# A change to a kernel

A Trainium2 kernel in raw Bass for eight cores. Each change is traced through the code before it is run; then its result is given, and at the end why.

## The inputs

From the reference program:

~~~python
D_MODEL = 1024
BATCH = 1
SEQ = 1024
DEPTH = 2
CHUNK = 64
N_EVEN = (DEPTH + 1) // 2
N_ODD = DEPTH // 2
D_FF = 4 * D_MODEL
RMS_EPS = 1e-6
RET_WIDTH = D_MODEL // 2
RET_HEADS = 4
RET_HEAD_DIM = RET_WIDTH // RET_HEADS
RET_ROPE_BASE = 10000.0
GN_EPS = 1e-5
POOL_WIDTH = D_MODEL - RET_WIDTH
POOL_WINDOWS = (2, 4, 8, 16)
POOL_GROUPS = len(POOL_WINDOWS)
POOL_GROUP_DIM = POOL_WIDTH // POOL_GROUPS
AB_IN_WIDTH = 4 * RET_WIDTH + POOL_WIDTH
AB_OUT_WIDTH = RET_WIDTH + POOL_WIDTH
ATT_HEADS = 16
ATT_HEAD_DIM = D_MODEL // ATT_HEADS
LEFT_CHUNKS = 8
BAND = (LEFT_CHUNKS + 1) * CHUNK
REL_CLIP = 128
N_REL = 2 * REL_CLIP + 1
NEG_INF = -1e30
kernel_name = "hybrid_retention_pool_chunkattn_trunk"
_drawn_inputs = setup_inputs
def setup_inputs(seed: int = 0) -> dict:
    key = jax.random.key(seed)
    ks = jax.random.split(key, 16)
    f32 = jnp.float32
    def nrm(k, shape, scale):
        return jax.random.normal(k, shape, f32) * scale
    return {
        "x": nrm(ks[0], (BATCH, SEQ, D_MODEL), 1.0),
        "mix_norm": 1.0 + nrm(ks[1], (DEPTH, D_MODEL), 0.05),
        "ffn_norm": 1.0 + nrm(ks[2], (DEPTH, D_MODEL), 0.05),
        "w_ffn_in": nrm(ks[3], (DEPTH, D_MODEL, D_FF), D_MODEL ** -0.5),
        "w_ffn_out": nrm(ks[4], (DEPTH, D_FF, D_MODEL), D_FF ** -0.5),
        "ab_w_in": nrm(ks[5], (N_EVEN, D_MODEL, AB_IN_WIDTH), D_MODEL ** -0.5),
        "ab_gn_gain": 1.0 + nrm(ks[6], (N_EVEN, RET_WIDTH), 0.05),
        "ab_w_pool": nrm(ks[7], (N_EVEN, POOL_GROUPS, POOL_GROUP_DIM, POOL_GROUP_DIM), POOL_GROUP_DIM ** -0.5),
        "ab_pool_scale": 1.0 + nrm(ks[8], (N_EVEN, POOL_WIDTH), 0.1),
        "ab_w_out": nrm(ks[9], (N_EVEN, AB_OUT_WIDTH, D_MODEL), AB_OUT_WIDTH ** -0.5),
        "c_w_qkv": nrm(ks[10], (N_ODD, D_MODEL, 3 * D_MODEL), D_MODEL ** -0.5),
        "c_rel_bias": nrm(ks[11], (N_ODD, ATT_HEADS, N_REL), 0.5),
        "c_w_out": nrm(ks[12], (N_ODD, D_MODEL, D_MODEL), D_MODEL ** -0.5),
        "final_norm": 1.0 + nrm(ks[13], (D_MODEL,), 0.05),
    }
def setup_inputs(seed=0):
    import zlib
    import numpy as np
    out = dict(_drawn_inputs(seed))
    spreads = {}
    factors = {'ab_gn_gain': 2.897, 'c_rel_bias': 2.669}
    for name, (base, spread) in spreads.items():
        noise = np.random.default_rng([zlib.crc32(name.encode()), seed]).standard_normal(out[name].shape)
        drawn = base * np.exp(spread * noise) if base else spread * noise
        out[name] = __import__('jax').numpy.asarray(drawn.astype(out[name].dtype))
    for name, factor in factors.items():
        out[name] = (out[name] * factor).astype(out[name].dtype)
    return out
~~~

## The kernel

This version passes the check below. Parts that the changes do not touch are left out, as marked.

~~~python
from contextlib import ExitStack
import concourse.bass as bass
from concourse import mybir
CORES = 8
P = 128
D = 1024
S = 1024
KT = D // P
OWN = S // CORES
CHUNK = 64
BACK = 8 * CHUNK
WIN = BACK + OWN
PRE = S - WIN
WB, PB = WIN // P, PRE // P
HW = WIN // 2
BANK = 512
RET_HEADS = 4
POOL_WINDOWS = (16, 8, 4, 2)
GROUPS = len(POOL_WINDOWS)
HALO = max(POOL_WINDOWS)
EDGE = max(POOL_WINDOWS)
FB = 4
PAIRS = 8
DH = 64
TURNED = ((3, (0, 1)), (5, (2, 3)), (6, (4, 5)), (7, (6,)), (None, (7,)))
TURNED_IN = {g: i for i, (g, _) in enumerate(TURNED)}
OUT1 = [(j, half) for j in range(KT // 2 - 2) for half in (0, 1)] + [
    (j, half) for half in (0, 1) for j in (KT // 2 - 2, KT // 2 - 1)]
RMS_EPS = 1e-6
GN_EPS = 1e-5
MASKED = -1e30
RET_TURN = 5
WARM_UP = 14
KB = PB + WB - 1
U_V0 = 0
U_K0 = U_V0 + KT // 2
U_HEAD = U_K0 + RET_HEADS
# ... lines 38 to 40 left out
U_VQ = U_K1 + 1
# ... lines 42 to 45 left out
N_UNITS = U_BACK1 + KT * FB
RAW, SPARE, IN_X, IN_G, ONCE = 4, 2, 4, 2, 4
U_SPARE, U_IN_X, U_IN_G = U_VQ + 4, U_K1B + 4, U_OUT1 + 6
SLOTS, IN_G_SLOTS, MORE_SLOTS = 3, 2, 4
U_IN_G_SLOTS, U_KEYS_SLOT, U_MORE_SLOTS = U_OUT1 + 2, U_IN1 + 2, U_IN1 + 3
PARTS = ((0, BANK), (BANK, BANK // 2), (BANK + BANK // 2, BANK // 2))
LAST_PARTS = ((0,), (1, 2))
Y_CUT = 384
AHEAD = 5
IN1 = [(j, p) for js in ((0, 1), *((j,) for j in range(2, 2 * FB))) for ps in ((0, 1), (2, 3)) for j in js for p in ps]
IN1_END = [max(n for n, (i, _) in enumerate(IN1) if i == j) for j in range(2 * FB)]
HIDDEN_TURN, HIDDEN_HI = 4, 5
C_K0 = 0
C_HEAD = C_K0 + RET_HEADS
# ... lines 60 to 62 left out
PAIRS_FB = KT // 2
PRODUCTS = 7 * PAIRS_FB
SUMS = ("M5", "M7", "M6", "M3")
MINUS = ("M6", "M7", "M4")
HALF_SLOTS = 2 * SLOTS
EARLY = HALF_SLOTS - 1
def product_order():
    order = []
    for j in range(PAIRS_FB - 1):
        order += [(j, "M1"), (j, "M5"), (j, "M2")] + [(j - 1, "M4")] * (j > 0) + [(j, "M6"), (j, "M3"), (j, "M7")]
    j = PAIRS_FB - 1
    return order + [(j, "M1"), (j, "M5"), (j - 1, "M4"), (j, "M6"), (j, "M2"), (j, "M7"), (j, "M3"), (j, "M4")]
ORDER = product_order()
AT = {jm: x for x, jm in enumerate(ORDER)}
T_ID = 0
T_GN = T_ID + P
T_PS = T_GN + RET_HEADS
T_CNT = T_PS + GROUPS
T_KD = T_CNT + GROUPS * WB * EDGE
T_ALL = T_KD + RET_HEADS * KB
F32 = mybir.dt.float32
F32R = mybir.dt.float32r
ALU = mybir.AluOpType
ACT = mybir.ActivationFunctionType
AX = mybir.AxisListType
class Chain:
    def __init__(self, eng, sem):
        self.eng, self.sem, self.k = eng, sem, 0
    def link(self, ins):
        ins.then_inc(self.sem, 1)
        self.k += 1
        self.eng.wait_ge(self.sem, self.k)
def is_up(u):
    return U_MLP0 <= u < U_K1 and (u - U_MLP0) // KT % 2 == 0
def whole(n):
    return sum(not is_up(u) for u in range(n))
def places(first, more, skip_up=False):
    free, made, taken, products = [(i, None, N_UNITS) for i in range(first)], first, [], []
    for u in range(N_UNITS):
# ... lines 102 to 112 left out
        place, before, times = free.pop(0)
# ... lines 114 to 117 left out
LAND = places(RAW, {U_SPARE: SPARE * [N_UNITS], U_IN_X: IN_X * [N_UNITS], U_IN_G: IN_G * [N_UNITS] + ONCE * [1]})
SPLIT, HALF_SPLIT = places(SLOTS, {U_IN_G_SLOTS: IN_G_SLOTS * [2], U_KEYS_SLOT: [N_UNITS],
                                   U_MORE_SLOTS: MORE_SLOTS * [N_UNITS]}, skip_up=True)
def landing(u):
    return 1 if LAND[u][1] is None else landing(LAND[u][1]) + 1
def halves(x):
    return x.rearrange("p (c n) -> p c n", c=2)
def trunk(nc, weights, x_in, gains_in, small, rot, decay, w_pool, bias_in, gain_in, out):
    with ExitStack() as ctx:
        def sb(name, shape, dt=F32):
            return ctx.enter_context(nc.sbuf_tensor(name, shape, dt))
        def sem(name):
            return ctx.enter_context(nc.semaphore(name))
        def place():
            return (nc.sbuf_base + 31) // 32 * 32
        def alias(name, shape, dt, offset):
            return nc.alloc_sbuf_tensor_at(name, shape, dt, offset=offset)
        x_at = place()
        X = sb("X", [P, KT, WIN])
# ... lines 137 to 145 left out
        R = sb("R", [P, S])
        T = sb("T", [P, T_ALL])
# ... lines 148 to 155 left out
        KD = sb("KD", [P, RET_HEADS * KB])
# ... lines 157 to 162 left out
        M = sb("M", [P, 13952])
        PS = ctx.enter_context(nc.psum_tensor("PS", [P, 8, BANK], F32))
        PSf = PS[:, :, :].rearrange("p b n -> p (b n)")
        def m(at, n):
            return M[:, at:at + n]
        ident = T[:, T_ID:T_ID + P]
        Gp_hi = alias("Gp_hi", [P, KT, PRE], F32R, a_at)
        Gp_lo = alias("Gp_lo", [P, KT, PRE], F32R, a_at + 4 * KT * PRE)
        Xf = X[:, :, :].rearrange("p k n -> p (k n)")
        V0 = [Xf[:, BANK * b:BANK * (b + 1)] for b in range(PB + WB)]
        def a_lo(name, k, n):
            return alias(name, [P, n], F32, a_at + 4 * WIN * (KT + k))
        k_tok = a_lo("k_tok", 3, KB * P)
        kp = alias("kp", [P, PRE], F32, a_at + 4 * (WIN * (KT + 3) + KB * P))[:, :]
        state = [a_lo(f"state{h}", k, WB * P) for h, k in enumerate((5, 2, 6, 7))]
        cos, sin = m(0, S), m(1024, S)
        kT = [m(2048 + WIN * h, WIN) for h in range(RET_HEADS)]
        TR = m(4608, S)
        qT, q_dec, gate, sg, O, sq, probs = (m(5632 + WIN * i, WIN) for i in range(7))
        XP = m(5632, KT * PRE).rearrange("p (k n) -> p k n", k=KT)
        dec = m(10112, RET_HEADS * 2 * P)
        HWIN = HALO + WIN
        tok, summed = m(11136, HWIN), [m(11792, HWIN), TR[:, 0:HWIN]]
        pooled_y = m(12448, WIN)
        SQ = [TR, m(11136, S)]
        T_hi = alias("T_hi", [P, 3, PAIRS_FB, HW], F32R, m_at)
        T_lo = alias("T_lo", [P, 3, PAIRS_FB, HW], F32R, m_at + 4 * 3 * PAIRS_FB * HW)
        c_at = 6 * PAIRS_FB * HW
        c1 = [m(c_at + WIN * i, WIN) for i in (0, 1)]
        c2 = [m(c_at + WIN * (2 + i), WIN) for i in (0, 1)]
        SQ1, SS2 = [m(12160 + WIN * i, WIN) for i in (0, 1)], m(0, WIN)
        scaled = [m(c_at + WIN * (4 + i), WIN) for i in (0, 1)]
        diff, diff_g, b22_g, *t_sum = (m(c_at + WIN * 4 + HW * i, HW) for i in range(6))
        V1 = alias("V1", [P, WB, D], F32, a_at)
        ks_at = a_at + 4 * WB * D
        K_s = [[alias(f"K_s{i}{a}", [P, WIN], F32R, ks_at + 4 * WIN * (2 * i + a)) for a in (0, 1)] for i in (0, 1)]
        K_lo = [alias(f"K_lo{i}", [P, WIN], F32R, ks_at + 4 * WIN * (4 + i)) for i in (0, 1)]
        XT = m(0, D)
        Q_s = [alias(f"Q_s{a}", [P, PAIRS, P], F32R, m_at + 4 * (1024 + D * a)) for a in (0, 1)]
        Q_tok = O_tok = m(3072, D)
        AT_hi = alias("AT_hi", [P, KT, P], F32R, m_at + 4 * 4096)
        AT_lo = alias("AT_lo", [P, KT, P], F32R, m_at + 4 * 5120)
        prob = [m(6144 + WIN * i, WIN) for i in (0, 1)] + [
            alias(f"prob{i}", [P, WIN], F32, ks_at + 4 * WIN * (4 + i))[:, :] for i in (2, 3)]
        PT = [m(7424 + WIN * a, WIN) for a in (0, 1)]
        gain_row = m(8704, D)
        K_in = m(9728, WIN)
        bias = [m(10368 + WIN * i, WIN) for i in range(4)] + [Xf[:, D * IN_X:D * IN_X + WIN]]
        NBIAS = len(bias)
        N_hi = alias("N_hi", [P, KT, P], F32R, m_at + 4 * 1024)
        N_lo = alias("N_lo", [P, KT, P], F32R, m_at + 4 * 2048)
        h_relu = [m(6144 + BANK * i, BANK) for i in (0, 1)]
        h_sq = [m(7168 + BANK * i, BANK) for i in (0, 1)]
        Y = m(10752, D)
        XG = m(11776, D)
        XS = [m(9728 + BANK * i, BANK) for i in (0, 1)]
        H_hi = alias("H_hi", [P, KT * FB, P], F32R, g_at)
        H_lo = alias("H_lo", [P, KT * FB, P], F32R, g_at + 4 * KT * FB * P)
        more = [[alias(f"more{i}{lo}", [P, D], F32R, a_at + 4 * D * at) for lo, at in enumerate(pair)]
                for i, pair in enumerate(((WB, WB + 1), (0, 1), (2, 3), (WB + 2, WB + 3), (4, WB + 4)))]
        in_g_hi = alias("in_g_hi", [P, IN_G_SLOTS, D], F32R, g_at)
        in_g_lo = alias("in_g_lo", [P, IN_G_SLOTS, D], F32R, g_at + 4 * IN_G_SLOTS * D)
        in_g = alias("in_g", [P, ONCE + IN_G, D], F32, g_at + 8 * IN_G_SLOTS * D)
        def landed_at(u):
            n = LAND[u][0]
            if n < RAW:
                return raw[:, n, :]
            n -= RAW
            if n < SPARE:
                return (spare[:, :], m(12928, D))[n]
            n -= SPARE
            if n < IN_X:
                return Xf[:, D * n:D * (n + 1)]
            return in_g[:, (n - IN_X - IN_G) % (IN_G + ONCE), :]
        def raw_quarter(u, second):
            return landed_at(u).rearrange("p (m two c) -> p two m c", two=2, c=P)[:, second]
        def product_w(x, lo):
            at = BANK * (HALF_SPLIT[x][0] % 2)
            return (W_hi, W_lo)[lo][:, HALF_SPLIT[x][0] // 2, at:at + BANK]
        def blocks4(x):
            return x.rearrange("p (m c) -> p m c", c=P)
        def product_raw(fb, j, name):
            u1, u2 = up_units(fb, j)
            if name == "M5":
                return blocks4(sum5[:, :])
            return raw_quarter(u2 if name in ("M7", "M4") else u1, name in ("M2", "M3", "M4"))
        def up_units(fb, j):
            u = U_MLP0 + 2 * KT * fb + 2 * j
            return u, u + 1
        def up_bank(j, of):
            return ((4, 5, 6), (7, 2, 3))[j % 2][of]
        def up_ps(j, of):
            return PS[:, up_bank(j, of), 0:HW]
        def w_part(u, lo):
            n = SPLIT[u][0]
            if n < SLOTS:
                return (W_hi, W_lo)[lo][:, n, :]
            n -= SLOTS
            if n < IN_G_SLOTS:
                return (in_g_hi, in_g_lo)[lo][:, n, :]
            return more[n - IN_G_SLOTS][lo][:, :]
# ... lines 264 to 289 left out
        bias_landed = [sem(f"bias_landed{i}") for i in range(NBIAS)]
        s_done, negm_ready, exp_done, share_ready = sem("s_done"), sem("negm_ready"), sem("exp_done"), sem("share_ready")
        pt_done, pt_ready, o_done, o_ready = sem("pt_done"), sem("pt_ready"), sem("o_done"), sem("o_ready")
        ot_done, at_hi, at_ready = sem("ot_done"), sem("at_hi"), sem("at_ready")
# ... lines 294 to 309 left out
        def pair_of(c):
            return 2 * (c % 2)
        def window_of(c):
            return PS[:, pair_of(c):pair_of(c) + 2, 0:HW]
        def value_bank(half, b):
            return ((2, 3, 4, 0, 1), (5, 2, 3, 4, 0))[half][b]
        V1_UNITS = [(U_VQ + KT * half + 2 * j, half, j) for half in (0, 1) for j in range(KT // 2)]
        def o_ps(n):
            return PS[:, 5, HW:HW + DH] if n % 2 == 0 else PS[:, 7, P:P + DH] if n < 2 * PAIRS - 3 else PS[:, 3, 0:DH]
        def ot_ps(i):
            pairs = TURNED[i][1]
            return PS[:, 4 if i == len(TURNED) - 1 else 2, 0:P * len(pairs)], slice(pairs[0], pairs[-1] + 1)
        def turned_at(k):
            return PS[:, (2, 3, 6, 7)[k % 4], P * (k // 4):P * (k // 4 + 1)]
        PT_PS = PSf[:, 6 * BANK:6 * BANK + WIN]
        @block.sync
        def _(sp):
# ... lines 327 to 349 left out
            for u in range(KT // 2, N_UNITS):
                unit(u)
            for half, cols in enumerate((slice(0, Y_CUT), slice(Y_CUT, D))):
                sp.wait_ge(y_ready[half], 1)
                sp.dma_start(out[:, cols], Y[:, cols]).then_inc(out_landed, 16)
            sp.wait_ge(out_landed, 32)
        @block.gpsimd
# ... lines 357 to 375 left out
        def _(pe):
            def passes(u, hi, lo):
                return (w_part(u, 0), hi), (w_part(u, 0), lo), (w_part(u, 1), hi)
            def col_unit(u, c, hi, lo, first=HALO, width=HW, order=range(KT), ready=None, before={}, prior=False):
                pe.wait_ge(w_lo, whole(u + 1))
                if c < 2:
# ... lines 382 to 398 left out
                last.then_inc(unit_done, 1)
            def row_tile(to, u, kk, hi, lo, start, stop):
                cols = slice(BANK * kk, BANK * (kk + 1))
                for i, (x, w) in enumerate(((hi, 0), (lo, 0), (hi, 1))):
                    last = pe.matmul(to, x, w_part(u, w)[:, cols], start=start and i == 0, stop=stop and i == 2)
                return last
            def spread(at, cols):
                for b in range(cols.shape[1]):
                    last = pe.transpose(PSf[:, at + P * b:at + P * (b + 1)], cols[:, b:b + 1].to_broadcast([P, P]), ident)
                return last
            def norm_sums(v, blocks, bank=6):
                pe.wait_ge(ss_added, KT * (v + 1))
                for b in range(blocks):
                    at = bank * BANK + P * b
                    last = pe.transpose(PSf[:, at:at + P], (SS2 if v == 2 else R)[:, P * b:P * (b + 1)], ident)
                last.then_inc(stat_done, 1)
            def norm_spread(v, blocks, bank=6):
                pe.wait_ge(inv_ready, v + 1)
                spread(bank * BANK, R_tok[:, 0:blocks]).then_inc(spread_done, 1)
            def wide(to, w, x):
                for c in range(0, WIN, BANK):
                    n = min(BANK, WIN - c)
                    last = pe.matmul(PSf[:, to * BANK + c:to * BANK + c + n], w, x[:, c:c + n], start=True, stop=True)
                return last
            def turn_keys(h):
                pe.wait_ge(k_rot, h + 1)
                if h:
                    pe.wait_ge(state_ready, h)
                for b in range(KB):
                    of = kp[:, P * b:P * (b + 1)] if b < PB else kT[h][:, P * (b - PB):P * (b - PB + 1)]
                    last = pe.transpose(PSf[:, 6 * BANK + P * b:6 * BANK + P * (b + 1)], of, ident)
                last.then_inc(k_turned, 1)
            def states(h):
                pe.wait_ge(k_decayed, h + 1)
                for b in range(KB):
                    at = 6 * BANK + P * max(0, b - PB + 1)
                    last = pe.matmul(PSf[:, at:at + P], k_tok[:, P * b:P * (b + 1)], V0[b][:, P * h:P * (h + 1)],
                                     start=(b == 0 or b >= PB), stop=(b >= PB - 1))
                last.then_inc(state_done, 1)
            def retention(h):
                def block(x, b):
                    return x[:, P * b:P * (b + 1)]
# ... lines 441 to 443 left out
                for b in range(WB):
                    last = pe.matmul(PSf[:, 4 * BANK + P * b:4 * BANK + P * (b + 1)], block(kT[h], b), block(qT, b),
                                     start=True, stop=True)
                last.then_inc(score_done, 1)
                pe.wait_ge(q_decayed, h + 1)
# ... lines 449 to 452 left out
                for b in range(WB):
                    pe.matmul(out_ps[b], block(q_dec, b), block(state[h], b), start=(P * b % BANK == 0), stop=False)
                for b in range(WB):
                    pe.wait_ge(p_ready, WB * h + b + 1)
                    pe.matmul(out_ps[b], block(probs, b), V0[PB + b][:, P * h:P * (h + 1)], start=False,
                              stop=(b == WB - 1 or P * (b + 1) % BANK == 0)).then_inc(pv_done, 1)
            def turn_retention(h):
                pe.wait_ge(o_scaled, h + 1)
                for b in range(WB):
                    last = pe.transpose(PSf[:, 4 * BANK + P * b:4 * BANK + P * (b + 1)], O[:, P * b:P * (b + 1)], ident)
                last.then_inc(ret_turned, 1)
            def pool_product(i):
                if i == 0:
                    pe.wait_ge(wp_landed, 16)
                pe.wait_ge(pooled, i + 1)
                wide(6, WP[:, P * i:P * (i + 1)], pooled_y).then_inc(mix_done, 1)
            pe.wait_ge(const_set, 1)
            for _ in range(WARM_UP):
                pe.matmul(PS[:, 7, 0:P], warm[:, :], warm[:, :], start=True, stop=True)
            for j in range(KT // 2):
                u = U_V0 + j
# ... lines 474 to 492 left out
            for h in range(RET_HEADS):
                before = {}
                if h == 0:
                    def norm0():
                        pe.wait_ge(v_read, PB + WB)
                        norm_sums(0, PB + WB)
# ... lines 499 to 501 left out
                if h >= 2:
                    before[2] = lambda h=h: states(h - 2)
                col_unit(U_K0 + h, C_K0 + h, G_hi, G_lo, before=before, prior=True)
            for h in range(RET_HEADS):
                u, c = U_HEAD + 3 * h, C_HEAD + 3 * h
# ... lines 507 to 514 left out
            def mixed(k):
                return (head_ready, k + 1) if k < RET_HEADS else (pool_ready, k - RET_HEADS + 1)
            for n in range(KT):
                col_unit(U_OUT0 + n, C_OUT0 + n, A_hi, A_lo, first=0, order=(0, 1, 2, 4, 5, 6, 3, 7),
                         ready=mixed if n == 0 else None, before={4: lambda: pool_product(GROUPS - 1)} if n == 0 else {})
            t1, t2 = slice(HALO, HALO + HW), slice(HALO + HW, HWIN)
            def product(fb, j, name, bank, start, of, ready=None):
                x = PRODUCTS * fb + AT[j, name]
                pe.wait_ge(up_ready, x + 1)
                for m in range(PAIRS_FB):
                    if ready is not None and fb == 0 and j == 0:
                        pe.wait_ge(ready, m + 1)
                    hi, lo = of(m)
                    for i, (w, b) in enumerate(((0, hi), (0, lo), (1, hi))):
                        last = pe.matmul(up_ps(j, bank), product_w(x, w)[:, P * m:P * (m + 1)], b,
                                         start=start and m == 0 and i == 0, stop=(m == PAIRS_FB - 1 and i == 2),
                                         skip_group_check=True)
                last.then_inc(up_done, 1)
            def left(k):
                return G_hi[:, k, t1], G_lo[:, k, t1]
            def right(k):
                return G_hi[:, k, t2], G_lo[:, k, t2]
            def summed(i, m):
                return T_hi[:, i, m, :], T_lo[:, i, m, :]
            for fb in range(FB):
                for j, name in ORDER:
                    pair = PAIRS_FB * fb + j
                    c = C_MLP0 + KT * fb
                    if name == "M1":
                        if j >= 2:
                            pe.wait_ge(c21_made, pair - 1)
                        product(fb, j, name, 0, True, lambda m: left(2 * m), first_ready)
                    if name == "M5":
                        if j == 1:
                            pe.wait_ge(unit_read, c)
                        if j >= 2:
                            pe.wait_ge(c12_made, pair - 1)
                        product(fb, j, name, 2, True, lambda m: right(2 * m), first_ready)
                    if name == "M2":
                        if j >= 2:
                            pe.wait_ge(q_read, pair - 1)
                        product(fb, j, name, 1, True, lambda m: left(2 * m + 1), b2_ready)
                    if name == "M6":
                        pe.wait_ge(q_kept, pair + 1)
                        product(fb, j, name, 0, False, lambda m: summed(0, m), t2_ready)
                    if name == "M3":
                        pe.wait_ge(r_kept, pair + 1)
                        product(fb, j, name, 2, False, lambda m: right(2 * m + 1))
                    if name == "M7":
                        pe.wait_ge(u_kept, pair + 1)
                        product(fb, j, name, 0, False, lambda m: summed(1, m), t3_ready)
                    if name == "M4":
                        pe.wait_ge(c22_made, pair + 1)
                        product(fb, j, name, 0, False, lambda m: summed(2, m), t4_ready)
                    if fb == 0 and (j, name) == (0, "M7"):
                        norm_sums(1, WB, bank=0)
# ... lines 571 to 583 left out
            def turn_queries(half):
                pe.wait_ge(q1_read, half + 1)
                for g in range(PAIRS // 2):
                    at = BANK * half + P * g
                    last = pe.transpose(PS[:, 6 + half, P * g:P * (g + 1)], Q_tok[:, at:at + P], ident)
                last.then_inc(q1_turned, 1)
            def turn_own(half):
                pe.wait_ge(qs_ready, half + 1)
                for g in range(KT // 2):
                    k = KT // 2 * half + g
                    last = pe.transpose(PS[:, 6 + half, P * g:P * (g + 1)], X[:, k, BACK:WIN], ident)
                last.then_inc(x_turned, 1)
# ... lines 596 to 640 left out
            def out_tile(j, half, kk):
                u, k = U_OUT1 + OUT1.index((j, half)), 2 * j + kk
                pe.wait_ge(w_lo, whole(u + 1))
                pe.wait_ge(at_ready, [i for i, (_, pairs) in enumerate(TURNED) if k in pairs][0] + 1)
                if k == 0:
                    pe.wait_ge(unit_read, C_K1 + PAIRS)
                last = row_tile(PS[:, half, :], u, kk, AT_hi[:, k, :], AT_lo[:, k, :], start=(k == 0), stop=(k == KT - 1))
                if kk:
                    last.then_inc(unit_done, 1)
            def out_unit(j, half):
                out_tile(j, half, 0)
                out_tile(j, half, 1)
            def turn_outputs(i):
                g, pairs = TURNED[i]
                to, _ = ot_ps(i)
                pe.wait_ge(o_ready, 2 * pairs[-1] + 2)
                if g is not None:
                    pe.wait_ge(negm_ready, min(2 * g + 3, 2 * PAIRS))
                for n, k in enumerate(pairs):
                    last = pe.transpose(to[:, P * n:P * (n + 1)], O_tok[:, P * k:P * (k + 1)], ident)
                last.then_inc(ot_done, 1)
            def scores1(g, a):
                n = 2 * g + a
                if a == 0:
                    pe.wait_ge(k1_ready, g + 1)
                    if g == 0:
                        pe.wait_ge(qs_ready, 2)
                        pe.wait_ge(v1_read, 2 * WB)
                if g:
                    pe.wait_ge(negm_ready, n - 1)
                    if a and g >= 2:
                        pe.wait_ge(o_ready, n - 4)
                    elif g - 2 in TURNED_IN:
                        pe.wait_ge(at_ready, TURNED_IN[g - 2] + 1)
                rows = slice(DH * a, DH * (a + 1))
                banks = [(PS[:, 2 + 2 * a + half, 0:HW], slice(HW * half, HW * (half + 1))) for half in (0, 1)]
                for to, cols in banks:
                    pe.matmul(to, Q_s[a][:, g, :], K_s[g % 2][a][:, cols], start=True, stop=False)
                for to, cols in banks:
                    last = pe.matmul(to, Q_s[a][rows, g, :], K_lo[g % 2][rows, cols], start=False, stop=True)
                last.then_inc(s_done, 1)
            def turn_probs(g, a):
                n = 2 * g + a
                pe.wait_ge(exp_done, n + 1)
                if n:
                    pe.wait_ge(pt_ready, n)
                    if a == 0 and g < PAIRS - 1:
                        pe.wait_ge(o_ready, n)
                else:
                    pe.wait_ge(xt_copied, 2)
                for b in range(WB):
                    last = pe.transpose(PT_PS[:, P * b:P * (b + 1)], prob[n % 4][:, P * b:P * (b + 1)], ident)
                last.then_inc(pt_done, 1)
            def attend(g, a):
                n = 2 * g + a
                pe.wait_ge(pt_ready, n + 1)
                if a == 0:
                    pe.wait_ge(negm_ready, min(n + 4, 2 * PAIRS))
                cols = slice(DH * n, DH * (n + 1))
                for b in range(WB):
                    last = pe.matmul(o_ps(n), PT[a][:, P * b:P * (b + 1)], V1[:, b, cols],
                                     start=(b == 0), stop=(b == WB - 1))
                last.then_inc(o_done, 1)
            key_tiles(1, range(0, 4))
            turn_queries(1)
            key_tiles(1, range(4, KT))
            turn_own(1)
# ... lines 708 to 739 left out
            def turn_residual(half):
                pe.wait_ge(xt_added, half + 1)
                for k in range(KT // 2 * half, KT // 2 * (half + 1)):
                    pe.transpose(turned_at(k), XT[:, P * k:P * (k + 1)], ident).then_inc(n_turned, 1)
            def turn_hidden(j):
                pe.wait_ge(h_squared, j + 1)
                if j >= 2:
                    pe.wait_ge(h_ready, j - 1)
                for g in range(4):
                    last = pe.transpose(PS[:, 6 + j % 2, P * g:P * (g + 1)], h_sq[j % 2][:, P * g:P * (g + 1)], ident)
                last.then_inc(h_turned, 1)
# ... lines 751 to 781 left out
        def _(act):
            link = Chain(act, act_step).link
            def slot_free(before):
                if isinstance(before, tuple):
                    act.wait_ge(up_done, before[1] + 1)
                else:
                    act.wait_ge(unit_done, whole(before + 1))
# ... lines 789 to 801 left out
            def split(u):
                if u >= N_UNITS:
                    return
                act.wait_ge(raw_landed[LAND[u][0]], 16 * landing(u))
                before = SPLIT[u][1]
                if before is not None:
                    slot_free(before)
                elif u >= U_MORE_SLOTS:
                    act.wait_ge(o_done, 2 * PAIRS)
                elif u >= U_KEYS_SLOT:
                    act.wait_ge(s_done, 2 * PAIRS)
                elif u >= U_IN_G_SLOTS:
                    act.wait_ge(unit_done, whole(U_OUT1))
                act.copy(w_part(u, 0), landed_at(u)).then_inc(w_hi, 1)
            def square(v, k):
                if k >= 2:
                    act.wait_ge(ss_added, KT * v + k - 1)
                act.activation(SQ1[k % 2], X[:, k, :], ACT.Square).then_inc(sq_ready, 1)
            def norm_root(v, blocks):
                act.wait_ge(ss_ready, v + 1)
                act.activation(sd_tok[:, 0:blocks], ss_tok[:, 0:blocks], ACT.Sqrt, bias=eps[:, 0:1],
                               scale=1.0 / D).then_inc(sd_ready, 1)
            def norm_factor(v, width, bank=6, func=ACT.Copy):
                act.wait_ge(spread_done, v + 1)
                act.activation(R[:, 0:width], PSf[:, bank * BANK:bank * BANK + width], func).then_inc(r_ready, 1)
            def gained(v, k):
                return gains[:, KT * v + k:KT * v + k + 1]
# ... lines 829 to 846 left out
            def decay_keys(h):
                act.wait_ge(k_turned, h + 1)
                if h == 0:
                    act.wait_ge(r_ready, 1)
                else:
                    act.wait_ge(state_done, h)
                for b in range(KB):
                    at = 6 * BANK + P * b
                    last = act.activation(k_tok[:, P * b:P * (b + 1)], PSf[:, at:at + P], ACT.Copy,
                                          scale=KD[:, KB * h + b:KB * h + b + 1])
                last.then_inc(k_decayed, 1)
# ... lines 858 to 867 left out
            def pool_split(i):
                act.wait_ge(mix_done, i + 1)
                act.activation(A_hi[:, RET_HEADS + i, :], PSf[:, 6 * BANK:6 * BANK + WIN], ACT.Copy,
                               scale=T[:, T_PS + i:T_PS + i + 1]).then_inc(pool_hi, 1)
# ... lines 872 to 896 left out
            def ahead(u, n):
                if n >= KT - 2 and u + KT < U_K1:
                    fb = (u + KT - U_MLP0) // (2 * KT)
                    for x in range(2 * (n - KT + 2), 2 * (n - KT + 3)):
                        split_product(PRODUCTS * fb + x)
                else:
                    split(u + n + 2)
# ... lines 904 to 924 left out
            def tile_hi(fb, n):
                pair, c_tile = PAIRS_FB * fb + n // 2, (c1, c2)[n % 2][n // 2 % 2]
                if n % 2 == 0:
                    act.wait_ge(q_read, pair + 1)
                    act.wait_ge(c12_made, pair + 1)
                    link(act.activation(c_tile, c_tile, ACT.Relu))
                else:
                    act.wait_ge(c22_made, pair + 1)
                    act.wait_ge(c21_made, pair + 1)
                    link(act.activation(c_tile[:, HW:WIN], c_tile[:, HW:WIN], ACT.Relu, scale=-1.0))
                link(act.activation(c_tile, c_tile, ACT.Square))
                act.copy(A_hi[:, n, :], c_tile).then_inc(a_hi, 1)
# ... lines 937 to 981 left out
            def copy_queries(half):
                act.wait_ge(q1_turned, half + 1)
                for a in (0, 1):
                    own = slice(DH * a, DH * (a + 1))
                    last = act.copy(Q_s[a][own, 4 * half:4 * half + 4, :].rearrange("p g n -> p (g n)"),
                                    PS[own, 6 + half, :])
                last.then_inc(qs_hi, 1)
            def copy_own(half):
                act.wait_ge(x_turned, half + 1)
                act.copy(XT[:, BANK * half:BANK * (half + 1)], PS[:, 6 + half, :]).then_inc(xt_copied, 1)
            def keys_hi(g):
                act.wait_ge(unit_read, C_K1 + g + 1)
                if g >= 2:
                    act.wait_ge(s_done, 2 * g - 2)
                for a in (0, 1):
                    own = slice(DH * a, DH * (a + 1))
                    last = act.copy(K_s[g % 2][a][own, :], K_in[own, :])
                last.then_inc(k1_hi, 1)
# ... lines 1000 to 1017 left out
            def exp(n):
                act.wait_ge(negm_ready, n + 1)
                act.activation(prob[n % 4], prob[n % 4], ACT.Exp, scale=-1.0, bias=row[:, n:n + 1],
                               accum_out=row[:, 16 + n:17 + n]).then_inc(exp_done, 1)
            def copy_probs(n):
                act.wait_ge(pt_done, n + 1)
                act.copy(PT[n % 2], PT_PS).then_inc(pt_ready, 1)
            def outputs_hi(i):
                of, k = ot_ps(i)
                act.wait_ge(ot_done, i + 1)
                act.copy(AT_hi[:, k, :].rearrange("p g n -> p (g n)"), of).then_inc(at_hi, 1)
# ... lines 1029 to 1064 left out
            def last_square(i):
                first, n = PARTS[i]
                act.wait_ge(xt_added, 3 + i)
                act.activation(Y[:, first:first + n], XT[:, first:first + n], ACT.Square,
                               accum_out=fin[:, i:i + 1]).then_inc(xt_sq, 1)
            def residual_square(half):
                act.wait_ge(xt_added, half + 1)
                act.activation(XS[half], XT[:, BANK * half:BANK * (half + 1)], ACT.Square,
                               accum_out=stat[:, half:half + 1]).then_inc(xt_sq, 1)
# ... lines 1074 to 1081 left out
            def hidden_hi(j):
                act.wait_ge(h_turned, j + 1)
                act.wait_ge(w_lo, whole(U_IN_G + IN_G + ONCE))
                act.wait_ge(unit_done, whole(U_IN_G_SLOTS + 2 * IN_G_SLOTS + SLOTS))
                act.copy(H_hi[:, 4 * j:4 * j + 4, :].rearrange("p g n -> p (g n)"), PS[:, 6 + j % 2, :]).then_inc(h_hi, 1)
            def hidden_square(j):
                act.wait_ge(unit_done, whole(U_IN1 + IN1_END[j] + 1))
                if j >= 2:
                    act.wait_ge(h_turned, j - 1)
                act.activation(h_relu[j % 2], PS[:, 4 + j % 2, :], ACT.Relu).then_inc(h_relued, 1)
                act.wait_ge(h_relued, j + 1)
                act.activation(h_sq[j % 2], h_relu[j % 2], ACT.Square).then_inc(h_squared, 1)
# ... lines 1094 to 1113 left out
        def _(dve):
            link = Chain(dve, dve_step).link
            def split(u):
                if u >= N_UNITS:
                    return
                dve.wait_ge(w_hi, whole(u + 1) - 1)
                dve.tensor_tensor(w_part(u, 1), landed_at(u), w_part(u, 0).bitcast(F32), ALU.subtract).then_inc(w_lo, 1)
            def low(to, of, gain, hi):
                return dve.scalar_tensor_tensor(out=to, in0=of, scalar=gain, in1=hi.bitcast(F32), op0=ALU.mult,
                                                op1=ALU.subtract)
            def gained(v, k):
                return gains[:, KT * v + k:KT * v + k + 1]
            def add_squares(v, k, width):
                of, total = (SQ1 if v else SQ)[k % 2][:, 0:width], (SS2 if v == 2 else R)[:, 0:width]
                dve.wait_ge(sq_ready, KT * v + k + 1)
                if k == 0:
                    dve.tensor_copy(total, of).then_inc(ss_added, 1)
                else:
                    dve.wait_ge(ss_added, KT * v + k)
                    dve.tensor_tensor(total, total, of, ALU.add).then_inc(ss_added, 1)
            def token_sums(v, blocks, bank=6):
                dve.wait_ge(stat_done, v + 1)
                dve.tensor_reduce(ss_tok[:, 0:blocks], PSf[:, bank * BANK:bank * BANK + P * blocks].rearrange(
                    "p (b n) -> p b n", b=blocks), AX.X, ALU.add).then_inc(ss_ready, 1)
            def inverse_root(v, blocks):
                token_sums(v, blocks)
                dve.wait_ge(sd_ready, v + 1)
                dve.reciprocal(R_tok[:, 0:blocks], sd_tok[:, 0:blocks]).then_inc(inv_ready, 1)
                dve.wait_ge(r_ready, v + 1)
# ... lines 1143 to 1145 left out
            def split_first(half, landed, ready):
                cols = slice(BANK * half, BANK * (half + 1))
                dve.wait_ge(landed, 16)
                link(dve.tensor_copy(w_part(0, 0)[:, cols], landed_at(0)[:, cols]))
                dve.tensor_tensor(w_part(0, 1)[:, cols], landed_at(0)[:, cols], w_part(0, 0)[:, cols].bitcast(F32),
                                  ALU.subtract).then_inc(ready, 1)
            split_first(0, first_landed, first_lo)
# ... lines 1153 to 1167 left out
            def by_head(x):
                return x.rearrange("p (h n) -> p h n", h=RET_HEADS)
# ... lines 1170 to 1190 left out
            link(dve.tensor_tensor(sin, sin, R[:, :], ALU.mult))
            win, pre = slice(PRE, S), slice(0, PRE)
            def rotate_keys(h):
                c = C_K0 + h
# ... lines 1195 to 1200 left out
                dve.tensor_tensor(kp, ps_pre, cos[:, pre], ALU.mult)
                for to, of in ((slice(0, 64), slice(64, P)), (slice(64, P), slice(0, 64))):
                    dve.tensor_tensor(TR[to, pre], ps_pre[of], sin[to, pre], ALU.mult)
                    last = dve.tensor_tensor(halves(TR[to, win]), ps[of], halves(sin[to, win]), ALU.mult)
                last.then_inc(unit_read, 1)
                dve.wait_ge(unit_read, c + 1)
                dve.tensor_tensor(kp, kp, TR[:, pre], ALU.add)
                dve.tensor_tensor(kT[h], kT[h], TR[:, win], ALU.add).then_inc(k_rot, 1)
            def carry_state(h):
                block_decay = (1.0 - 2.0 ** (-5 - h)) ** P
                dve.wait_ge(state_done, h + 1)
                last = dve.tensor_copy(state[h][:, 0:P], PS[:, 6, 0:P])
                for b in range(1, WB):
                    link(last)
                    last = dve.scalar_tensor_tensor(out=state[h][:, P * b:P * (b + 1)], in0=state[h][:, P * (b - 1):P * b],
                                                    scalar=block_decay, in1=PSf[:, 6 * BANK + P * b:6 * BANK + P * (b + 1)],
                                                    op0=ALU.mult, op1=ALU.add)
                last.then_inc(state_ready, 1)
# ... lines 1219 to 1223 left out
            def blocks(x):
                return x.rearrange("p (b n) -> p b n", b=WB)
            def rotate_query(h):
# ... lines 1227 to 1233 left out
                dve.tensor_tensor(halves(qT), ps, halves(cos[:, win]), ALU.mult)
                for to, of in ((slice(0, 64), slice(64, P)), (slice(64, P), slice(0, 64))):
                    last = dve.tensor_tensor(halves(TR[to, win]), ps[of], halves(sin[to, win]), ALU.mult)
                last.then_inc(unit_read, 1)
                dve.wait_ge(unit_read, c + 1)
# ... lines 1239 to 1244 left out
            def pool_low(i):
                dve.wait_ge(pool_hi, i + 1)
                low(A_lo[:, RET_HEADS + i, :], PSf[:, 6 * BANK:6 * BANK + WIN], T[:, T_PS + i:T_PS + i + 1],
                    A_hi[:, RET_HEADS + i, :]).then_inc(pool_ready, 1)
# ... lines 1249 to 1268 left out
                def edges(x):
                    return x.rearrange("p (b n) -> p b n", b=WB)[:, :, 0:EDGE]
# ... lines 1271 to 1275 left out
            for h in range(RET_HEADS):
# ... lines 1277 to 1291 left out
                for b in range(WB):
                    cols = slice(P * b, P * (b + 1))
                    dve.scalar_tensor_tensor(out=probs[:, cols], in0=PSf[:, 4 * BANK + P * b:4 * BANK + P * (b + 1)],
                                             scalar=R_tok[:, PB + b:PB + b + 1], in1=dec[:, 2 * P * h:P * (2 * h + 1)],
                                             op0=ALU.mult, op1=ALU.mult).then_inc(p_ready, 1)
# ... lines 1297 to 1313 left out
            def split_product(x):
# ... lines 1315 to 1317 left out
                def of(name):
                    return product_raw(fb, j, name)
                def put_sum(to, a, b):
                    dve.tensor_tensor(of(to), a, b, ALU.add).then_inc(up_sum, 1)
                if name == "M1":
                    for u in up_units(fb, j):
# ... lines 1324 to 1339 left out
            def ahead(u, n):
                if n >= KT - 2 and u + KT < U_K1:
                    fb = (u + KT - U_MLP0) // (2 * KT)
                    for x in range(2 * (n - KT + 2), 2 * (n - KT + 3)):
                        split_product(PRODUCTS * fb + x)
                else:
                    split(u + n + 2)
# ... lines 1347 to 1388 left out
            def tile_lo(fb, n):
                dve.wait_ge(a_hi, KT * fb + n + 1)
                dve.tensor_tensor(A_lo[:, n, :], (c1, c2)[n % 2][n // 2 % 2], A_hi[:, n, :].bitcast(F32),
                                  ALU.subtract).then_inc(a_ready, 1)
# ... lines 1393 to 1425 left out
                u, c = U_MLP0 + 2 * KT * fb + KT, C_MLP0 + KT * fb
                for k in range(KT):
                    ahead(u, k)
                    if fb == 0 and k == 0:
                        dve.wait_ge(r_ready, 2)
                    dve.wait_ge(unit_done, whole(u + k + 1))
                    dve.tensor_tensor(halves(scaled[k % 2]), window_of(c + k), halves(R[:, 0:WIN]),
                                      ALU.mult).then_inc(unit_read, 1)
                    dve.wait_ge(unit_read, c + k + 1)
                    last = dve.tensor_tensor(X[:, k, :], X[:, k, :], scaled[k % 2], ALU.add)
                    if fb == FB - 1:
                        last.then_inc(x_made, 1)
                        dve.wait_ge(x_made, k + 1)
                        dve.wait_ge(g_hi, KT + k + 1)
                        low(G_lo[:, k, HALO:HWIN], X[:, k, :], gained(2, k), G_hi[:, k, HALO:HWIN]).then_inc(g_ready, 1)
                        add_squares(2, k, WIN)
            def keys_in(g):
                dve.wait_ge(unit_done, whole((U_K1 if g == 0 else U_K1B + g - 1) + 1))
                if g:
                    dve.wait_ge(k1_ready, g)
                dve.tensor_tensor(halves(K_in), PS[:, 0:2, 0:HW], halves(R[:, 0:WIN]), ALU.mult).then_inc(unit_read, 1)
            def keys_split(g):
                dve.wait_ge(k1_hi, g + 1)
                dve.wait_ge(unit_read, C_K1 + g + 1)
                for a in (0, 1):
                    own, other = slice(DH * a, DH * (a + 1)), slice(DH * (1 - a), DH * (2 - a))
                    dve.tensor_copy(K_s[g % 2][a][other, :], K_in[own, :])
                for a in (0, 1):
                    own = slice(DH * a, DH * (a + 1))
                    last = dve.tensor_tensor(K_lo[g % 2][own, :], K_in[own, :], K_s[g % 2][a][own, :].bitcast(F32),
                                             ALU.subtract)
                last.then_inc(k1_ready, 1)
            def queries_lo(half):
                dve.wait_ge(qs_hi, half + 1)
                for a in (0, 1):
                    own, other = slice(DH * a, DH * (a + 1)), slice(DH * (1 - a), DH * (2 - a))
                    pairs = slice(4 * half, 4 * half + 4)
                    last = dve.tensor_tensor(Q_s[a][other, pairs, :].rearrange("p g n -> p (g n)"), PS[own, 6 + half, :],
                                             Q_s[a][own, pairs, :].rearrange("p g n -> p (g n)").bitcast(F32), ALU.subtract)
                last.then_inc(qs_ready, 1)
            split(U_K1 + 2)
            inverse_root(2, WB)
            keys_in(0)
            for u, half, j in V1_UNITS:
                split(u + 2)
                if j == 0 and half == 0:
                    keys_split(0)
                split(u + 3)
                if half == 1 and j == 1:
                    queries_lo(0)
                if j == KT // 2 - 1:
                    dve.wait_ge(unit_done, whole(u + 2))
                    dve.tensor_scalar(Q_tok[:, BANK * half:BANK * (half + 1)], PS[:, 6 + half, :], R_tok[:, WB - 1:WB],
                                      DH ** -0.5, ALU.mult, ALU.mult).then_inc(q1_read, 1)
            def biased(n):
                a = n % 2
                dve.wait_ge(s_done, n + 1)
                dve.wait_ge(bias_landed[n % NBIAS], 16 * (n // NBIAS) + 16)
                dve.tensor_tensor_reduce(halves(prob[n % 4]), PS[:, 2 + 2 * a:4 + 2 * a, 0:HW], halves(bias[n % NBIAS]), -1.0,
                                         3.0e38, ALU.add, ALU.min, row[:, n:n + 1]).then_inc(negm_ready, 1)
            def output(n):
                dve.wait_ge(o_done, n + 1)
                dve.wait_ge(share_ready, n // 2 + 1)
                dve.tensor_scalar(O_tok[:, DH * n:DH * (n + 1)], o_ps(n), row[:, 32 + n:33 + n], None,
                                  ALU.mult).then_inc(o_ready, 1)
            def share(g):
                dve.wait_ge(exp_done, 2 * g + 2)
                dve.reciprocal(row[:, 32 + 2 * g:34 + 2 * g], row[:, 16 + 2 * g:18 + 2 * g]).then_inc(share_ready, 1)
            def outputs_lo(i):
                of, k = ot_ps(i)
                dve.wait_ge(at_hi, i + 1)
                dve.tensor_tensor(AT_lo[:, k, :].rearrange("p g n -> p (g n)"), of,
                                  AT_hi[:, k, :].rearrange("p g n -> p (g n)").bitcast(F32),
                                  ALU.subtract).then_inc(at_ready, 1)
            split(U_K1B + 2)
            queries_lo(1)
            keys_in(1)
            keys_split(1)
            split(U_K1B + 3)
            biased(0)
            biased(1)
            keys_in(2)
            for g in range(PAIRS):
                for n in (2 * g + 2, 2 * g + 3):
                    if n < 2 * PAIRS:
                        if n >= 4:
                            dve.wait_ge(pt_done, n - 3)
                        biased(n)
                share(g)
                if g + 2 < PAIRS:
                    keys_split(g + 2)
                if g + 3 < PAIRS:
                    split(U_K1B + g + 4)
                if g + 1 == PAIRS:
                    split(U_IN1 - 1)
                if g in TURNED_IN:
                    outputs_lo(TURNED_IN[g])
                if g + 2 == PAIRS:
                    split(U_OUT1 + 4)
                output(2 * g)
                if g + 3 < PAIRS:
                    keys_in(g + 3)
                else:
                    split(U_OUT1 + {5: 2, 6: 5, 7: 8}[g])
                output(2 * g + 1)
                if PAIRS - 3 <= g < PAIRS - 1:
                    split(U_OUT1 + {5: 3, 6: 6}[g])
            outputs_lo(len(TURNED) - 1)
            def residual(half):
                cols = slice(BANK * half, BANK * (half + 1))
                dve.wait_ge(unit_done, whole(U_OUT1 + OUT1.index((KT // 2 - 1, half)) + 1))
                dve.tensor_tensor(XT[:, cols], XT[:, cols], PS[:, half, :], ALU.add).then_inc(xt_added, 1)
            def residual_last(half):
                dve.wait_ge(unit_done, whole(U_BACK1 + KT * FB // 2 * (half + 1)))
# ... lines 1540 to 1562 left out
            def hidden_lo(j):
                dve.wait_ge(h_hi, j + 1)
                dve.tensor_tensor(H_lo[:, 4 * j:4 * j + 4, :].rearrange("p g n -> p (g n)"), PS[:, 6 + j % 2, :],
                                  H_hi[:, 4 * j:4 * j + 4, :].rearrange("p g n -> p (g n)").bitcast(F32),
                                  ALU.subtract).then_inc(h_ready, 1)
# ... lines 1568 to 1587 left out
def _col(w):
    return list(w.reshape(KT, P, -1, P).transpose(2, 1, 0, 3).reshape(-1, P, D))
def _rows(w, half):
    return list(w[:, BANK * half:BANK * (half + 1)].reshape(-1, 2, P, BANK).transpose(0, 2, 1, 3).reshape(-1, P, D))
def _shape_tables():
    import numpy as np
    f = np.float32
    log_g = np.log1p(-np.exp2(-5.0 - np.arange(RET_HEADS)))
    p, c = np.arange(P)[:, None], np.arange(P)[None, :]
    within = np.exp(np.abs(c - p)[None] * log_g[:, None, None])
    within = np.where(c // CHUNK < p // CHUNK, 0.0, within) * P ** -0.5
    from_start = np.exp(np.broadcast_to(c, (P, P))[None] * log_g[:, None, None])
    decay = np.concatenate([within, from_start], axis=2).transpose(1, 0, 2)
    end = np.array([PRE - P * t for t in range(PB)] + [P] * (WB - 1))
    key_decay = np.exp((end[None, None, :] - p[:, :, None]) * log_g[None, :, None]) * P ** -0.5
    return decay.reshape(P, -1).astype(f), key_decay.reshape(P, RET_HEADS * KB).astype(f)
# ... lines 1604 to 1616 left out
def kernel(x, mix_norm, ffn_norm, w_ffn_in, w_ffn_out, ab_w_in, ab_gn_gain, ab_w_pool, ab_pool_scale, ab_w_out,
# ... lines 1618 to 1629 left out
    def part(i, n):
        return w_in[:, i * ret + n * P:i * ret + (n + 1) * P]
# ... lines 1632 to 1638 left out
    for fb in range(FB):
        cols = slice(fb * D, (fb + 1) * D)
        units += _col(w_ffn_in[0][:, cols]) + _col(w_ffn_out[0][cols])
    keys = _col(w_qkv[:, D:2 * D])
    units += keys[:1]
# ... lines 1644 to 1671 left out
    for core in range(CORES):
        rot, cnt, seen = _core_tables(core)
        small = np.concatenate(
            [np.eye(P, dtype=np.float32)]
            + [ab_gn_gain[0].reshape(RET_HEADS, P).T, ab_pool_scale[0].reshape(GROUPS, P)[groups].T, cnt, key_decay],
            axis=1)
        own = {
            "x_in": padded[OWN * core:OWN * core + S].T.reshape(KT, P, S),
            "small": small,
            "rot": rot,
            "bias_in": np.where(seen[None], banded, np.float32(MASKED)),
        }
        maps.append({**shared, **{name: np.ascontiguousarray(a) for name, a in own.items()}})
    nc = bacc.Bacc("TRN2", target_bir_lowering=False, num_devices=CORES)
    names = ("weights", "x_in", "gains_in", "small", "rot", "decay", "w_pool", "bias_in", "gain_in")
    args = [nc.dram_tensor(name, maps[0][name].shape, F32, kind="ExternalInput").ap() for name in names]
    out = nc.dram_tensor("out", (OWN, D), F32, kind="ExternalOutput").ap()
# ... lines 1689 to 1692 left out
~~~

## The check

Each version is built for the chip and then run in the instruction-level simulator with its race detector on. The run must end, and the outputs must be finite and agree with the reference within bounds. A version can fail by a data race, a semaphore race, a deadlock, NaN or inf, wrong values, a read of memory that it has not written, or a refusal by the build. The simulator fills memory that was never written with NaN and refuses most reads of bytes that still belong to an earlier tile. The race detector takes semaphore waits and drains, with what follows from them, as order. Queue order serves between TensorE's matmuls and transposes, except in the row-tile case below; on another engine it does not order a compute instruction's write after an earlier compute instruction's read, whatever the distance. It also counts as data races, when nothing orders them, two engines on one PSUM bank and 32-partition quadrant, reads included; two matmuls from different row tiles of one tiling mode into one bank and quadrant; and two Pool instructions in which different Q7 cores both read or both write the same 16 partitions, the cores being counted from each operand's start partition. A wait on an engine's compute instruction covers its earlier compute instructions. Most reads of SBUF or PSUM bytes last written under another tensor's name are refused, padding included.

## Change 1, to the kernel above

~~~diff
--- before.py
+++ after.py
@@ -196,7 +196,8 @@
         V1 = alias("V1", [P, WB, D], F32, a_at)
         ks_at = a_at + 4 * WB * D
         K_s = [[alias(f"K_s{i}{a}", [P, WIN], F32R, ks_at + 4 * WIN * (2 * i + a)) for a in (0, 1)] for i in (0, 1)]
-        K_lo = [alias(f"K_lo{i}", [P, WIN], F32R, ks_at + 4 * WIN * (4 + i)) for i in (0, 1)]
+        K_lo = [alias(f"K_lo{a}", [P, WIN], F32R, ks_at + 4 * WIN * (4 + a)) for a in (0, 1)]
+        K_none = [alias(f"K_none{a}", [P, WIN], F32, ks_at + 4 * WIN * (4 + a)) for a in (0, 1)]
         XT = m(0, D)
         Q_s = [alias(f"Q_s{a}", [P, PAIRS, P], F32R, m_at + 4 * (1024 + D * a)) for a in (0, 1)]
         Q_tok = O_tok = m(3072, D)
@@ -672,12 +673,11 @@
                         pe.wait_ge(o_ready, n - 4)
                     elif g - 2 in TURNED_IN:
                         pe.wait_ge(at_ready, TURNED_IN[g - 2] + 1)
-                rows = slice(DH * a, DH * (a + 1))
                 banks = [(PS[:, 2 + 2 * a + half, 0:HW], slice(HW * half, HW * (half + 1))) for half in (0, 1)]
                 for to, cols in banks:
                     pe.matmul(to, Q_s[a][:, g, :], K_s[g % 2][a][:, cols], start=True, stop=False)
                 for to, cols in banks:
-                    last = pe.matmul(to, Q_s[a][rows, g, :], K_lo[g % 2][rows, cols], start=False, stop=True)
+                    last = pe.matmul(to, Q_s[a][:, g, :], K_lo[a][:, cols], start=False, stop=True)
                 last.then_inc(s_done, 1)
             def turn_probs(g, a):
                 n = 2 * g + a
@@ -1450,9 +1450,11 @@
                 for a in (0, 1):
                     own, other = slice(DH * a, DH * (a + 1)), slice(DH * (1 - a), DH * (2 - a))
                     dve.tensor_copy(K_s[g % 2][a][other, :], K_in[own, :])
+                if g:
+                    dve.wait_ge(s_done, 2 * g)
                 for a in (0, 1):
                     own = slice(DH * a, DH * (a + 1))
-                    last = dve.tensor_tensor(K_lo[g % 2][own, :], K_in[own, :], K_s[g % 2][a][own, :].bitcast(F32),
+                    last = dve.tensor_tensor(K_lo[a][own, :], K_in[own, :], K_s[g % 2][a][own, :].bitcast(F32),
                                              ALU.subtract)
                 last.then_inc(k1_ready, 1)
             def queries_lo(half):
@@ -1466,6 +1468,8 @@
             split(U_K1 + 2)
             inverse_root(2, WB)
             keys_in(0)
+            for a in (0, 1):
+                dve.memset(K_none[a][DH * (1 - a):DH * (2 - a), :], 0.0)
             for u, half, j in V1_UNITS:
                 split(u + 2)
                 if j == 0 and half == 0:
@@ -1500,10 +1504,10 @@
             split(U_K1B + 2)
             queries_lo(1)
             keys_in(1)
-            keys_split(1)
             split(U_K1B + 3)
             biased(0)
             biased(1)
+            keys_split(1)
             keys_in(2)
             for g in range(PAIRS):
                 for n in (2 * g + 2, 2 * g + 3):
~~~

### Trace

1. The hunks, in order.
 - Aliases: `K_lo` is now indexed by head `a` instead of `g % 2`, at the same places, `ks_at + 4 * WIN * (4 + a)`. A new `K_none[a]`, F32, `[P, WIN]`, lies on the same bytes under another name.
 - `scores1`: the second pair of matmuls now contracts all 128 rows of `Q_s[a]` and `K_lo[a]`. `rows` is gone.
 - `keys_split`: for g > 0 there is a wait `s_done >= 2g` before the `K_lo` writes, which now go to `K_lo[a][own]`.
 - After `keys_in(0)`: two DVE memsets of the other 64 rows of `K_none[a]`.
 - `keys_split(1)` moves behind `biased(0)` and `biased(1)`.

2. Placement. WIN = 640 and WB = 5, so `ks_at = a_at + 20480`. Index 4 covers a_at + 30720 to 33280, and index 5 covers 33280 to 35840. `prob2` and `prob3` use indices 6 and 7, so there is no overlap. The allocation does not grow. Both names cover exactly the same byte range.

3. Do the memsets hit A_lo, which the last down units still read? They follow `keys_in(0)` on DVE, which waits for `unit_done` up to U_K1 + 1. PE increments that semaphore after the earlier down-unit matmuls, and matmuls complete in program order. This closes.

4. Is the single `K_lo[a]` overwritten too early? For g = 1 the wait is `s_done >= 2`, meaning scores n = 0 and n = 1 are complete. For g = 4 it is 8, so n = 7 is complete. For g = 7 it is 14, so n = 13 is complete. Each is exactly the last reader of pair g-1. `K_s` writes still alternate by `g % 2`, with `keys_hi` waiting `s_done >= 2g - 2`. This closes.

5. Could the new wait deadlock? `keys_split(1)` needs `s_done` 2, which `biased(1)` has already waited for. `scores1(0, a)` needs `k1_ready` 1, `qs_ready` 2 and `v1_read` 2 * WB. `keys_split(0)` and `queries_lo(1)` supply the first two ahead of it on DVE. In the loop at g = 0, `keys_split(2)` needs 4, and `biased(3)` just waited for 4. At g = 5, `keys_split(7)` needs 14, and `biased(13)` waited for 14. `scores1(1, 0)` needs `k1_ready` 2 and `negm_ready` 1, and both still come. `keys_in(2)` needs `k1_ready` 2, which is issued before it. `key_tiles` is partly left out. Nothing printed closes a cycle.

6. Arithmetic. For a = 0, `Q_s[0]` rows 0 to 63 hold q high and rows 64 to 127 hold q low, as `queries_lo` writes them. The old product used rows 0 to 63 only, q high times key low. With zeros in rows 64 to 127 of the moving operand the added terms vanish, and a = 1 mirrors this. Values would agree if the zero bytes are read.

7. Operand rules. The stationary and moving operands both start at partition 0 with 128 rows, and the output has 320 columns in one bank. The matmul has `start=False` onto the same bank elements that the first pair set. The memset is a DVE write to SBUF at partition 64 or 0 with 64 rows. All of this is legal.

8. Who writes each byte of `K_lo[a][:, cols]`, and under which name? For a = 0, rows 0 to 63 come from `dve.tensor_tensor(K_lo[a][own, :], ...)` under `K_lo0`. Rows 64 to 127 come only from `dve.memset(K_none[a][DH * (1 - a):DH * (2 - a), :], 0.0)` under `K_none0`. No `keys_split` trip writes the other rows of `K_lo`. For a = 1, rows 0 to 63 are the `K_none1` ones.

9. Is the memset at least ordered before the read? The memsets precede `keys_split(0)` on DVE, and PE waits `k1_ready >= 1`. A wait on an engine's compute instruction covers its earlier compute instructions. Order is sound, so this is no race.

10. Does that order make the read acceptable? The check refuses most reads of bytes last written under another tensor's name. The first such read is in `scores1(0, 0)`: `pe.matmul(to, Q_s[a][:, g, :], K_lo[a][:, cols], ...)`. Half its rows last carry the name `K_none0`. The unchanged views here rely on `.bitcast(F32)` of one tensor, which keeps the name, whereas `K_none` is its own alias. The old `rows` slice read only rows that `K_lo` had written. The suspicion stands, and it holds on every schedule.

11. Later users of these bytes. `more` slots 3 and up take them after `o_done >= 2 * PAIRS` and write under their own names before reading. This is clean.

12. Weighing. Order, slot reuse, values and progress all hold. The one fault is that the low-key matmul reads zeros written under `K_none`, which is met at the first score tile whatever the timing. A lesser possibility is that the write of a neighbouring half re-labels the range, which would let it pass. The forecast is a refused read.

Verdict before the run: it reads memory that it has not written, or goes out of bounds (chance of passing: 8 in 100).

### Result

The version read memory that it had not written, or went out of bounds.

~~~text
RuntimeError: Attempt to read data for sbuf tensor K_lo0_64 (id: 45) accessed memory that's potentially conflicting with
  - K_none0_66 (line 134, 
~~~

## Trying a fix

Steps 8 and 10 found this fault. `K_lo0_64` is the view that `scores1` reads, and `K_none0_66` is the alias that the memset wrote; the list is cut after line 134. The repair must write the zero rows as `K_lo[a]`. Both heads need it, and `K_lo`'s F32R type must stay.

~~~diff
--- before.py
+++ after.py
@@ -198,5 +198,4 @@
         K_s = [[alias(f"K_s{i}{a}", [P, WIN], F32R, ks_at + 4 * WIN * (2 * i + a)) for a in (0, 1)] for i in (0, 1)]
         K_lo = [alias(f"K_lo{a}", [P, WIN], F32R, ks_at + 4 * WIN * (4 + a)) for a in (0, 1)]
-        K_none = [alias(f"K_none{a}", [P, WIN], F32, ks_at + 4 * WIN * (4 + a)) for a in (0, 1)]
         XT = m(0, D)
         Q_s = [alias(f"Q_s{a}", [P, PAIRS, P], F32R, m_at + 4 * (1024 + D * a)) for a in (0, 1)]
@@ -1453,4 +1452,8 @@
                 if g:
                     dve.wait_ge(s_done, 2 * g)
+                else:
+                    for a in (0, 1):
+                        other = slice(DH * (1 - a), DH * (2 - a))
+                        dve.tensor_tensor(K_lo[a][other, :], K_in[other, :], K_in[other, :], ALU.subtract)
                 for a in (0, 1):
                     own = slice(DH * a, DH * (a + 1))
@@ -1469,6 +1472,4 @@
             inverse_root(2, WB)
             keys_in(0)
-            for a in (0, 1):
-                dve.memset(K_none[a][DH * (1 - a):DH * (2 - a), :], 0.0)
             for u, half, j in V1_UNITS:
                 split(u + 2)
~~~

At g = 0, subtracting `K_in` from itself gives zeros for finite keys, written as F32R under the name that is read. `keys_split(0)` has already waited for `K_in`, and `k1_ready` covers both subtractions before PE reads and before `keys_in(1)` rewrites `K_in`. Later trips leave those rows alone. No space or semaphore count changes. The remaining risk is the moved `keys_split(1)` meeting a left-out PE or ACT wait, which seems small. Chance of passing: 90 in 100.

The patched version passed the check.

The run confirms that zero rows written under `K_lo`'s own name are accepted, and that the rest of the change passes in the simulator; the patched version was not run on a chip. The patch quiets the name rule: the matmul finds the same zeros on the same bytes as before. It gives up a memset that needed no `K_in`, since the subtraction yields zero only for finite keys and waits for `k1_hi` first. The printed lines show no other such alias to mend.

## Why change 1 failed

The stated rule of the check decides: most reads of bytes last written under another tensor's name are refused, and this matmul's read of `K_lo[a]` is one of them. Before the change `keys_split` wrote both halves of `K_lo[g % 2]`, so the matmul read only rows that `K_lo` had written. The DVE write of the zeros stood before `keys_split(0)`, and PE waits for `k1_ready`, so by the code a chip would find the zeros there. Only the checker objects.

The trace in hindsight. The forecast was right. Steps 8 and 10 decided it: they find who writes the other rows, and under which name.

One step is false. Step 11 says "`more` slots 3 and up take them after `o_done >= 2 * PAIRS`". The bytes of `K_lo` cover a_at + 30720 to 35840. `more` places count in 4096 bytes, and places 7 and 8 (WB + 2, WB + 3) cover a_at + 28672 to 36864, so only `more[3]` touches them. `more[4]` uses places 4 and 9 and does not.

The refusal settles the doubt in step 12 about a neighbouring write re-labelling the range: it does not. The pass of the patched version supports steps 4 to 6 in the simulator. Step 5 leaned partly on `key_tiles`, which is left out.

To carry over. When a read is widened over bytes that a second alias fills, check for each row which tensor name wrote it last; ordering alone does not satisfy this check, and a write through the tensor that is read does.
